# A change to a kernel

A Trainium2 kernel in Tile. Each change is traced through the code before it is run; then its result is given, and at the end why.

## The inputs

From the reference program:

~~~python
D_MODEL = 1024
BATCH = 1
SEQ = 256
DEPTH = 1
CHUNK = 64
MIX_WIDTH = D_MODEL
GLA_HEADS = 4
GLA_DV = (MIX_WIDTH // 2) // GLA_HEADS
GLA_DK = GLA_DV // 2
GLA_GATE_RANK = 16
GLA_GATE_NORM = 16.0
RET_HEADS = 4
RET_DV = (MIX_WIDTH // 2) // RET_HEADS
RET_DK = RET_DV // 2
ROPE_BASE = 10000.0
N_EXPERTS = 32
TOP_K = 4
D_FF = D_MODEL
SWIGLU_ALPHA = 1.702
SWIGLU_LIMIT = 7.0
MOE_BLOCK = 256
LN_EPS = 1e-5
MAX_STREAM_OFFSET = 4096
DEEPNORM_ALPHA = (2.0 * DEPTH) ** 0.25
DEEPNORM_BETA = (8.0 * DEPTH) ** -0.25
PROJ_SIZES = (GLA_HEADS * GLA_DK, GLA_HEADS * GLA_DK, GLA_HEADS * GLA_DV, GLA_HEADS * GLA_DV, GLA_GATE_RANK,
              RET_HEADS * RET_DK, RET_HEADS * RET_DK, RET_HEADS * RET_DV, RET_HEADS * RET_DV)
PROJ_WIDTH = sum(PROJ_SIZES)
VALUE_BLOCKS = (2, 7)
kernel_name = 'hybrid_gla_retention_moe_deepnorm'
_first_inputs = setup_inputs
_narrow_inputs = setup_inputs
~~~

The reference program's inputs, by name, type and shape:

~~~text
x: float32 [1, 256, 1024]
positions: int32 [1, 256]
ln_in_g: float32 [1024]
ln_in_b: float32 [1024]
w_in: float32 [1, 1024, 3088]
gla_gate_w: float32 [1, 16, 256]
gla_gate_b: float32 [1, 256]
gla_norm_g: float32 [1, 128]
ret_norm_g: float32 [1, 512]
ret_norm_b: float32 [1, 512]
w_out: float32 [1, 1024, 1024]
ln1_g: float32 [1, 1024]
ln1_b: float32 [1, 1024]
router_w: float32 [1, 1024, 32]
router_b: float32 [1, 32]
moe_w1: float32 [1, 32, 1024, 2048]
moe_b1: float32 [1, 32, 2048]
moe_w2: float32 [1, 32, 1024, 1024]
moe_b2: float32 [1, 32, 1024]
ln2_g: float32 [1, 1024]
ln2_b: float32 [1, 1024]
~~~

## The kernel

This version passes the check below. Parts that the changes do not touch are left out, as marked.

~~~python
import math
from contextlib import ExitStack
import numpy as np
import concourse.bass as bass
import concourse.tile as tile
from concourse import mybir
from concourse.bass import ds
from concourse.masks import make_identity
from concourse._compat import with_exitstack
F32 = mybir.dt.float32
F32R = mybir.dt.float32r
I32 = mybir.dt.int32
U8 = mybir.dt.uint8
AF = mybir.ActivationFunctionType
ALU = mybir.AluOpType
AX = mybir.AxisListType
P = 128
D = 1024
S = 256
KC = D // P
NT = S // P
CH = 64
NCH = S // CH
E = 32
CAP = 64
EPS = 1e-5
ALPHA = 2.0 ** 0.25
BIG = 3.0e38
SIGM = "sigmoid_and_others"
WARM = 44
NS = 20
WH, WL = 3, 2
EXPLN = "natural_log_exp_and_others"
GIN, BIN, G1, B1, G2, B2, RG, RB, GG, IVF, SGN, NROW = 0, 8, 16, 24, 32, 40, 48, 52, 56, 57, 58, 59
@with_exitstack
def tile_layer(ctx: ExitStack, tc: tile.TileContext, x, positions, rows_d, bc_d, gate_d, w_in, wglr_d,
               w_out, rw_d, router_b, bias_d, moe_w1, moe_w2, out):
    nc = tc.nc
    V, A, G, T = nc.vector, nc.scalar, nc.gpsimd, nc.tensor
    def pool(stack, name, bufs=1, **kw):
        return stack.enter_context(tc.tile_pool(name=name, bufs=bufs, **kw))
    const = pool(ctx, "const")
# ... lines 43 to 45 left out
    hl = pool(late, "hl", side="right")
    def bank(tag, name):
        return psum.tile([P, 512], F32, tag=tag, name=name, bufs=4 if tag == "h" else 2)
    def slot(i, name, dt=F32):
        if i == NS:
            return const.tile([P, 2048], dt, tag="tokA", name=name)
        return slots_pool.tile([P, 2048], dt, tag=f"s{i}", name=name)
    def cut(tl, sizes, kinds):
        res_, at = [], 0
        for n, kd in zip(sizes, kinds):
            v = tl[:, at:at + n]
            at += n
            res_.append(v if kd is None else v.rearrange(kd[0], **kd[1]))
        assert at <= 2048
        return res_
    CT = ("p (c t) -> p c t", dict(c=2))
    def granule(i, src, k, n, name):
        g = slot(i, name).rearrange("p (k n) -> p k n", k=k)
        nc.sync.dma_start(g, src.rearrange("(k p) n -> p k n", p=P))
        return g
    def preload(table, after):
        with tc.issue_after(after.ins):
            A.preload_act_table_set(table)
    xt = const.tile([P, NT, D], F32, name="xt", tag="tokA")
    for t in range(NT):
        nc.sync.dma_start(xt[:, t, :], x[0, t * P:(t + 1) * P, :])
    s19 = slot(19, "misc")
    rotq, rotk, gatew, glrT, scan, upf, rows, w_glr = cut(
        s19, (512, 512, 256, 256, 128, 128, 128, 128),
        (CT, CT, None, None, None, None, None, ("p (k n) -> p k n", dict(k=KC))))
    gatew, glrT = gatew[0:32], glrT[0:32]
    nc.sync.dma_start(rows[:NROW], rows_d)
    nc.sync.dma_start(w_glr, wglr_d.rearrange("p (k n) -> p k n", k=KC))
    wi = w_in[0]
    def w_cols(c0, name, sl):
        return [granule(sl[kh], wi[kh * 512:(kh + 1) * 512, c0:c0 + 512], 4, 512, f"{name}{kh}") for kh in range(2)]
    w_gqk = w_cols(0, "w_gqk", (0, 1))
    s18 = slot(18, "rscore")
    sr, dist, posi = cut(s18, (1536, 256, 256), (("p (b h i) -> p b h i", dict(b=3, h=4)), None, None))
    posi = posi.bitcast(I32)
    nc.sync.dma_start(gatew, gate_d)
    nc.sync.dma_start(posi, positions.to_broadcast([P, S]))
    A.preload_act_table_set(EXPLN)
    ident = const.tile([P, P], F32, name="ident")
    make_identity(nc, ident)
    G.memset(scan, 1.0 / 16.0)
    G.affine_select(out=scan, in_=scan, compare_op=ALU.is_ge, fill=0.0, base=0,
                    pattern=[[1, P]], channel_multiplier=-1)
    G.memset(scan[0:CH, CH:P], 0.0)
    G.memset(upf, 1.0)
    G.affine_select(out=upf, in_=upf, compare_op=ALU.is_gt, fill=0.0, base=0,
                    pattern=[[-1, P]], channel_multiplier=1)
    G.memset(upf[CH:P, 0:CH], 0.0)
    up = const.tile([P, P], U8, name="up")
    G.tensor_copy(up, upf)
    ones = const.tile([P, P], F32, name="ones")
# ... lines 102 to 104 left out
    sg, ang, turns = cut(s17, (1536, 256, 256), (("p (b h i) -> p b h i", dict(b=3, h=4)), None, None))
    G.memset(sg[CH:P, 0:2, :, 0:CH], 0.0)
    seats = const.tile([P, CAP], F32, name="seats")
    G.iota(seats, pattern=[[1, CAP]], base=1, channel_multiplier=0, allow_small_or_imprecise_dtypes=True)
    sel = const.tile([P, E], F32, name="sel")
    G.memset(sel, 0.0)
    for i in range(4):
        G.affine_select(out=sel, in_=sel, compare_op=ALU.not_equal, fill=1.0, base=-32 * i,
                        pattern=[[-1, E]], channel_multiplier=1)
    lx = const.tile([P, NT, E + 4], F32, name="lx")
    G.memset(lx[:, :, E:], BIG)
    warm = bank("y", "warm")
    for _ in range(WARM):
        T.transpose(warm[:, 0:P], ident, ident)
    cols = const.tile([P, NROW], F32, name="cols")
    pc = bank("m", "pc")
    T.transpose(pc[:, :NROW], rows[:NROW], ident[:NROW, :NROW])
    V.tensor_copy(cols, pc[:, :NROW])
    def small(name, n, tag, dt=F32):
        return const.tile([P, n], dt, name=name, tag=f"{tag}{n}", bufs=2)
    def newton(y, w, ve):
        if ve.shape[-1] == 1:
            V.scalar_tensor_tensor(w, y, ve, y, op0=ALU.mult, op1=ALU.mult)
        else:
            V.tensor_mul(w, y, y)
            V.tensor_mul(w, w, ve)
        V.tensor_scalar(w, w, -0.5, 1.5, op0=ALU.mult, op1=ALU.add)
        V.tensor_mul(y, y, w)
    def rstd_act(var, n, name):
        ve, y, w = (small(name + q, n, q) for q in ("_v", "_y", "_w"))
        V.tensor_scalar(ve, var, EPS, None, op0=ALU.add)
        A.activation(y, ve, AF.Ln)
        A.activation(y, y, AF.Exp, scale=-0.5)
        newton(y, w, ve)
        return y
    def rstd_dve(var, n, name):
        ve, y, w = (small(name + q, n, q) for q in ("_v", "_y", "_w"))
        V.tensor_scalar(ve, var, EPS, None, op0=ALU.add)
        V.tensor_scalar(y.bitcast(I32), ve.bitcast(I32), -0.5, 1597463007.0, op0=ALU.mult, op1=ALU.add)
        for _ in range(3):
            newton(y, w, ve)
        return y
    def stats_tiles(name):
        return (const.tile([P, 2, 6], F32, name=name + "_st", tag="lnst", bufs=2),
                const.tile([P, 2], F32, name=name + "_mv", tag="lnmv", bufs=2))
    def split(src, k, n, name, into=None):
        if into is None:
            into = (hl.tile([P, 512], F32R, name=name + "_h", tag="wh", bufs=WH),
                    hl.tile([P, 512], F32R, name=name + "_l", tag="wl", bufs=WL))
        hi, lo = (v.rearrange("p (k n) -> p k n", k=k) for v in into)
        A.activation(hi, src, AF.Copy)
        V.tensor_sub(lo, src, hi.bitcast(F32))
        return hi, lo
    hTh = slot(11, "hTh", F32R).rearrange("p (k t) -> p k t", k=KC)
    hTl = slot(12, "hTl", F32R).rearrange("p (k t) -> p k t", k=KC)
    hT = slot(14, "hT").rearrange("p (k t) -> p k t", k=KC)
    for t in range(NT):
        ts = slice(t * P, (t + 1) * P)
        st, mv = stats_tiles(f"ln0_{t}")
        for i in range(2):
            V.bn_stats(st[:, i, :], xt[:, t, i * 512:(i + 1) * 512])
        V.bn_aggr(mv, st)
        r = rstd_act(mv[:, 1:2], 1, f"ln0_{t}")
        V.tensor_scalar(xt[:, t, :], xt[:, t, :], mv[:, 0:1], r, op0=ALU.subtract, op1=ALU.mult)
        for q in range(2):
            pt = bank("h", f"phT{t}{q}").rearrange("p (k t) -> p k t", k=4)
            for k in range(4):
                c = 4 * q + k
                T.transpose(pt[:, k, :], xt[:, t, c * P:(c + 1) * P], ident)
            for k in range(4):
                c = 4 * q + k
                gs, bs = cols[:, GIN + c:GIN + c + 1], cols[:, BIN + c:BIN + c + 1]
                if q:
                    A.activation(hT[:, c, ts], pt[:, k, :], AF.Identity, bias=bs, scale=gs)
                else:
                    V.tensor_scalar(hT[:, c, ts], pt[:, k, :], gs, bs, op0=ALU.mult, op1=ALU.add)
            cq = slice(4 * q, 4 * q + 4)
            A.activation(hTh[:, cq, ts], hT[:, cq, ts], AF.Copy)
            (V if q else G).tensor_sub(hTl[:, cq, ts], hT[:, cq, ts], hTh[:, cq, ts].bitcast(F32))
    def proj_T(w, name):
        ps = [bank("h", f"p_{name}{j}").rearrange("p (c t) -> p c t", c=2) for j in range(2)]
        for kh in range(2):
            for j in range(2):
                for c in range(2):
                    c0 = j * 256 + c * P
                    hi, lo = split(w[kh][:, :, c0:c0 + P], 4, P, f"{name}{j}{kh}{c}")
                    for k in range(4):
                        for i, (a, b) in enumerate(((hi, hTh), (hi, hTl), (lo, hTh))):
                            T.matmul(ps[j][:, c, :], a[:, k, :], b[:, 4 * kh + k, :],
                                     start=(kh == 0 and c == 0 and k == 0 and i == 0),
                                     stop=(kh == 1 and c == 1 and k == 3 and i == 2), skip_group_check=True)
        return ps
    pq, pk_ = proj_T(w_gqk, "gqk")
    w_rqk = w_cols(1552, "w_rqk", (2, 3))
    s10 = slot(10, "ln_in")
    bg, bb = cut(s10, (D, D), (None, None))
    for v, i in ((bg, 0), (bb, 1)):
        nc.sync.dma_start(v, bc_d[i:i + 1, :].to_broadcast([P, D]))
    w_gv = w_cols(512, "w_gv", (4, 5))
    w_rv = w_cols(2064, "w_rv", (6, 7))
    w_gg = w_cols(1024, "w_gg", (8, 9))
    glr = rows[:, 0:32].rearrange("p (t r) -> p t r", t=NT)
    pglr = [bank("m", f"pglr{t}") for t in range(NT)]
    for t in range(NT):
        for k in range(KC):
            T.matmul(pglr[t][:, 0:16], hT[:, k, t * P:(t + 1) * P], w_glr[:, k, :], start=(k == 0), stop=(k == KC - 1))
        V.tensor_copy(glr[:, t, :], pglr[t][:, 0:16])
    pgT = bank("m", "pgT")
    for t in range(NT):
        T.transpose(pgT[0:16, t * P:(t + 1) * P], glr[:, t, :], ident)
    V.tensor_copy(glrT[0:16, :], pgT[0:16, 0:S])
    s13 = slot(13, "gqk")
    gqT, gkT, dec = cut(s13, (512, 512, 1024), (CT, CT, ("p (h t) -> p h t", dict(h=4))))
    A.activation(gqT, pq, AF.Copy, scale=0.125)
    A.activation(gkT, pk_, AF.Copy)
    res = const.tile([P, NT, D], F32, name="res")
    for t in range(NT):
        G.tensor_mul(res[:, t, :], xt[:, t, :], bg)
        G.tensor_add(res[:, t, :], res[:, t, :], bb)
    pz = bank("m", "pz").rearrange("p (t c) -> p t c", t=NT)
    for t in range(NT):
        T.matmul(pz[:, t, :], glrT[:, t * P:(t + 1) * P], gatew, start=True, stop=True)
    la, lm, raw, swp = cut(hl.tile([P, 2048], F32, name="logs", tag="oTh"), (512,) * 4, (CT,) * 4)
    bT, eb, enb, edb = cut(hl.tile([P, 2048], F32, name="decays", tag="oTl"), (512,) * 4, (CT,) * 4)
    A.activation(la, pz, AF.Abs)
    V.tensor_scalar(lm, pz, 0.0, None, op0=ALU.min)
    A.activation(la, la, AF.Exp, scale=-1.0)
    A.activation(la, la, AF.Ln, bias=1.0)
    V.tensor_sub(la, lm, la)
    pb = bank("m", "pb").rearrange("p (c t) -> p c t", c=2)
    for c in range(2):
        for t in range(NT):
            T.matmul(pb[:, c, t * P:(t + 1) * P], la[:, t, c * P:(c + 1) * P], scan, start=True, stop=True)
    V.tensor_copy(bT, pb)
    A.activation(eb, bT, AF.Exp)
    A.activation(enb, bT, AF.Exp, scale=-1.0)
    b4 = bT.rearrange("p c (n s) -> p (c n) s", s=CH)
    V.tensor_sub(edb.rearrange("p c (n s) -> p (c n) s", s=CH),
                 b4[:, :, CH - 1:CH].to_broadcast([P, 2 * NCH, CH]), b4)
    last_exp = A.activation(edb, edb, AF.Exp)
    qe, qn, ke, kn = cut(slot(14, "gfac"), (512,) * 4, (CT,) * 4)
    kd, ka, kx, qx, sin, cos = cut(slot(15, "gcross"), (512, 512, 256, 256, 256, 256), (CT, CT, CT, CT, None, None))
    V.tensor_mul(qe, gqT, eb)
    G.tensor_mul(qn, gqT, enb)
    V.tensor_mul(kn, gkT, enb)
    G.tensor_mul(ke, gkT, eb)
    V.tensor_mul(kd, gkT, edb)
    ka4, kd4, kn4 = (v.rearrange("p c (n s) -> p (c n) s", s=CH) for v in (ka, kd, kn))
    G.tensor_copy(ka4[:, 0::2, :], kd4[:, 0::2, :])
    G.tensor_copy(ka4[:, 1::2, :], kn4[:, 1::2, :])
    for c in range(2):
        V.tensor_scalar(kx[:, c, 0:CH], kd[:, c, 0:CH], eb[:, c, 2 * CH - 1:2 * CH], None, op0=ALU.mult)
        V.tensor_scalar(qx[:, c, CH:P], qe[:, c, P + CH:S], eb[:, c, 3 * CH - 1:3 * CH], None, op0=ALU.mult)
    G.tensor_copy(kx[:, :, CH:P], kd[:, :, CH:P])
    G.tensor_copy(qx[:, :, 0:CH], qe[:, :, P:P + CH])
    lg = [math.log1p(-2.0 ** (-5.0 - h)) for h in range(4)]
    G.iota(dist, pattern=[[1, S]], base=0, channel_multiplier=-1, allow_small_or_imprecise_dtypes=True)
    A.activation(dist, dist, AF.Abs)
    for h in range(4):
        A.activation(dec[:, h, :], dist, AF.Exp, scale=lg[h])
    G.memset(dec[CH:P, :, 0:CH], 0.0)
    G.tensor_copy(turns, posi)
    V.tensor_scalar(ang, turns, cols[:, IVF:IVF + 1], None, op0=ALU.mult)
    MAGIC = 12582912.0
    V.tensor_scalar(turns, ang, 1.0 / (2.0 * math.pi), MAGIC, op0=ALU.mult, op1=ALU.add)
    V.tensor_scalar(turns, turns, -MAGIC, None, op0=ALU.add)
    c1 = 6.28125
    c2 = float(np.round((2 * math.pi - c1) * 2.0 ** 20) / 2.0 ** 20)
    c3 = 2 * math.pi - c1 - c2
    for c in (c1, c2, c3):
        V.scalar_tensor_tensor(ang, turns, -c, ang, op0=ALU.mult, op1=ALU.add)
    V.tensor_scalar(ang, ang, 3.1415925, -3.1415925, op0=ALU.min, op1=ALU.max)
    with tc.issue_after(last_exp.ins):
        A.activation(sin, ang, AF.Sin, scale=cols[:, SGN:SGN + 1])
        last_sin = A.activation(cos, ang, AF.Sin, scale=0.5)
    V.tensor_mul(cos, cos, cos)
    V.tensor_scalar(cos, cos, -2.0, 1.0, op0=ALU.mult, op1=ALU.add)
    preload(SIGM, last_sin)
    for j, pr in enumerate(proj_T(w_rqk, "rqk")):
        sc_ = 1.0 if j == 0 else 0.125
        A.activation(raw, pr, AF.Copy, scale=sc_)
        for q in range(4):
            A.activation(swp[32 * q:32 * q + 32], pr[32 * (q ^ 1):32 * (q ^ 1) + 32], AF.Copy, scale=sc_)
        rot = rotk if j else rotq
        V.tensor_mul(rot, raw, cos[:, None, :].to_broadcast([P, 2, S]))
        G.tensor_mul(swp, swp, sin[:, None, :].to_broadcast([P, 2, S]))
        V.tensor_add(rot, rot, swp)
    vals = cut(slot(16, "vals"), (1024, 1024), (("p (t n) -> p t n", dict(t=NT)),) * 2)
    def values(w, v, name):
        pv = [bank("h", f"p_{name}{t}") for t in range(NT)]
        for k in range(KC):
            hi, lo = split(w[k // 4][:, k % 4:k % 4 + 1, :], 1, 512, f"{name}{k}")
            for t in range(NT):
                ts = slice(t * P, (t + 1) * P)
                for i, (a, b) in enumerate(((hTh, hi), (hTl, hi), (hTh, lo))):
                    T.matmul(pv[t], a[:, k, ts], b[:, 0, :], start=(k == 0 and i == 0), stop=(k == KC - 1 and i == 2))
        for t in range(NT):
            A.activation(v[:, t, :], pv[t], AF.Copy)
    gv, rv = vals
    values(w_gv, gv, "gv")
    w_rg = w_cols(2576, "w_rg", (0, 1))
    half = [slice(0, CH), slice(CH, P)]
    los = [bank("y", f"lo{par}").rearrange("p (n c i) -> p n c i", n=2, c=2) for par in range(2)]
    his = [bank("m", f"hi{par}").rearrange("p (n c i) -> p n c i", n=2, c=2) for par in range(2)]
# ... lines 309 to 346 left out
    o = const.tile([P, NT, 8, P], F32, name="o", tag="tokA")
# ... lines 348 to 376 left out
    s19 = slot(19, "misc2")
# ... lines 378 to 381 left out
    rbt = const.tile([P, E], F32, name="rbt")
# ... lines 383 to 385 left out
    rws = const.tile([P, 2, E], F32, name="rws")
    V.tensor_reduce(rws[:, 0, :], rwg.rearrange("p k e -> p e k"), axis=AX.X, op=ALU.add)
    V.tensor_reduce(rws[:, 1, :], rwb.rearrange("p k e -> p e k"), axis=AX.X, op=ALU.add)
    cs = const.tile([P, E], F32, name="cs")
    c0 = const.tile([P, E], F32, name="c0")
# ... lines 391 to 396 left out
    G.affine_select(out=upto, in_=upto, compare_op=ALU.is_ge, fill=0.0, base=0,
                    pattern=[[1, P]], channel_multiplier=-1)
    oTh = hl.tile([P, 2048], F32R, name="oTh").rearrange("p (c t) -> p c t", c=8)
    oTl = hl.tile([P, 2048], F32R, name="oTl").rearrange("p (c t) -> p c t", c=8)
# ... lines 401 to 422 left out
    def mix_unit(kk, n, parts, t):
        ts = slice(t * P, (t + 1) * P)
        for i, (a, b) in enumerate(((oTh, 0), (oTl, 0), (oTh, 1))):
            T.matmul(pm[t][n], a[:, kk, ts], parts[b][:, 0, :], start=(kk == 0 and i == 0), stop=(kk == 7 and i == 2))
    held = {}
# ... lines 428 to 442 left out
    mask = const.tile([P, NT, E], F32, name="mask")
    gate = const.tile([P, NT, E], F32, name="gate")
    pos = const.tile([P, NT, E], F32, name="pos")
    top = const.tile([P, NT, 8], F32, name="top")
# ... lines 447 to 467 left out
        V.scalar_tensor_tensor(lt, cs, nmr, c0, op0=ALU.mult, op1=ALU.add)
# ... lines 469 to 480 left out
    late.close()
    mp = pool(ctx, "mp", side="right", reuse_waits="tile")
    bt = mp.tile([P, 2, 512], F32, name="bt")
    nc.sync.dma_start(bt, bias_d.rearrange("p (a n) -> p a n", a=2))
    def finish_routing():
# ... lines 486 to 488 left out
        most = const.tile([1, 1], F32, name="most")
        mosti = const.tile([1, 1], I32, name="mosti")
# ... lines 491 to 501 left out
    def one_hot(pos2, name):
        hot = mp.tile([P, NT, P], F32, name="hot" + name, tag="hot", bufs=2)
        for t in range(NT):
            V.tensor_tensor(hot[:, t, :].rearrange("p (e s) -> p e s", e=2),
                            seats[:, None, :].to_broadcast([P, 2, CAP]),
                            pos2[:, t, :, None].to_broadcast([P, 2, CAP]), op=ALU.is_equal)
        return hot
    def gather(hot, name):
        xg = mp.tile([P, KC, P], F32, name="xg" + name, tag="xg")
# ... lines 511 to 521 left out
        return xg
    def pair_product(ps, lhs, k, ws, first, last=False):
        for i in range(2):
            T.matmul(ps[i * CAP:(i + 1) * CAP, :], lhs[:, k, i * CAP:(i + 1) * CAP], ws[i],
                     start=first, stop=last, skip_group_check=True)
    def add_bias(ps, bsel, nb, at=0):
        r = slice(32 * (nb % 4), 32 * (nb % 4) + 32)
        T.matmul(ps, bsel[r, :], bt[r, nb // 4, at:at + ps.shape[-1]], start=False, stop=False, skip_group_check=True,
                 tile_position=(32 * (nb % 4), 0))
    def hidden(xg, sel2, load, name, mid=None):
        bsel = mp.tile([P, P], F32, name="bsel" + name, tag="bsel")
        G.tensor_copy(bsel.rearrange("p (e s) -> p e s", e=2), sel2[:, :, None].to_broadcast([P, 2, CAP]))
        blocks = (0, 2, 1, 3)
        ps = [bank("h", f"ph{name}{b}") for b in blocks]
        for k in range(KC):
            ws = [load("w1", i, k) for i in range(2)]
            for j, b in enumerate(blocks):
                pair_product(ps[j], xg, k, [w[:, b * 512:(b + 1) * 512] for w in ws], k == 0, k == KC - 1)
                if k == 4:
                    add_bias(ps[j], bsel, b)
        if mid:
            mid()
        aT = mp.tile([P, KC, P], F32, name="aT" + name, tag="aT")
        for hf in range(2):
            pglu, plin = ps[2 * hf:2 * hf + 2]
            glu = mp.tile([P, 512], F32, name=f"glu{name}{hf}", tag="glu", bufs=2)
            V.tensor_scalar(glu, pglu, 7.0, None, op0=ALU.min)
            A.activation(pglu, glu, AF.Sigmoid, scale=1.702)
            V.tensor_mul(glu, glu, pglu)
            V.tensor_scalar(plin, plin, 7.0, -7.0, op0=ALU.min, op1=ALU.max)
            V.scalar_tensor_tensor(glu, plin, 1.0, glu, op0=ALU.add, op1=ALU.mult)
            pa = bank("y", f"pa{name}{hf}").rearrange("p (k s) -> p k s", k=4)
            for k in range(4):
                T.transpose(pa[:, k, :], glu[:, k * P:(k + 1) * P], ident)
            A.activation(aT[:, hf * 4:hf * 4 + 4, :], pa, AF.Copy)
        return aT, bsel
    def outputs(aT, bsel, load, name):
        y = mp.tile([P, D], F32, name="y" + name, tag="y")
        py = [bank("y", f"py{name}{n}") for n in range(2)]
        for g in range(4):
            ws = [load("w2", i, g) for i in range(2)]
            for k in range(2):
                for n in range(2):
                    pair_product(py[n], aT, 2 * g + k, [w.rearrange("p (k n) -> p k n", k=2)[:, k, n * 512:(n + 1) * 512] for w in ws],
                                 g == 0 and k == 0, g == 3 and k == 1)
                    if g == 2 and k == 0:
                        add_bias(py[n], bsel, 4 + n)
        for n in range(2):
            A.activation(y[:, n * 512:(n + 1) * 512], py[n], AF.Copy)
        return y
    def gated(hot, gate2, name):
        hog = mp.tile([P, NT, P], F32, name="hog" + name, tag="hog")
        for t in range(NT):
            h_ = hot[:, t, :].rearrange("p (e s) -> p e s", e=2)
            G.tensor_tensor(hog[:, t, :].rearrange("p (e s) -> p e s", e=2), h_,
                            gate2[:, t, :, None].to_broadcast([P, 2, CAP]), op=ALU.mult)
        pg_ = bank("m", "pg" + name).rearrange("p (t s) -> p t s", t=4)
        for t in range(NT):
            T.transpose(pg_[:, t, :], hog[:, t, :], ident)
        gT = mp.tile([P, NT, P], F32, name="gT" + name, tag="gT")
        A.activation(gT, pg_[:, 0:NT, :], AF.Copy)
        return gT
    def spread(c_, n, tag, name):
        ps = bank(tag, name)
        for k in range(4):
            dg = mp.tile([P, P], F32, name=f"dg{name}{k}", tag="dg", bufs=2)
            G.tensor_scalar(dg, ident, cols[:, c_ + 4 * n + k:c_ + 4 * n + k + 1], None, op0=ALU.mult)
            T.matmul(ps[:, k * P:(k + 1) * P], ones, dg, start=True, stop=True)
        return ps
    st2 = const.tile([P, NT, 4, 6], F32, name="st2")
    mv2 = const.tile([P, NT, 2], F32, name="mv2")
    def scatter(y, gT, at, n, name, stats=False):
        for t in range(NT):
            po = bank("m", f"po{name}{at}{t}")
            T.matmul(po[:, 0:n], gT[:, t, :], y[:, at:at + n], start=True, stop=True)
            V.tensor_add(acc[:, t, at:at + n], acc[:, t, at:at + n], po[:, 0:n])
            if stats:
                for c in range(at, at + n, 256):
                    V.bn_stats(st2[:, t, c // 256, :], acc[:, t, c:c + 256])
    order = [5, 14, 15, 17, 6, 7, 13, 16, 18, 8, 9, NS, 0, 1, 11, 12, 2, 10, 4, 3, 19]
    seq = [0]
    def next_slot():
        i = seq[0]
        seq[0] += 1
        if i < len(order):
            return order[i]
        return [s_ for s_ in order if s_ != NS][(i - len(order)) % NS]
    NP = E // 2
    hots, xgs = {}, {}
    def begin(p):
        hots[p] = one_hot(pos[:, :, 2 * p:2 * p + 2], f"_{p}")
        xgs[p] = gather(hots[p], f"_{p}")
    begin(0)
    mosti = finish_routing()
    acc = None
    gb2 = None
    for p in range(NP):
        nm = f"_{p}"
        gT = gated(hots[p], gate[:, :, 2 * p:2 * p + 2], nm)
        def load(what, i, g):
            w = slot(next_slot(), f"{what}{nm}{i}_{g}")
            if what == "w1":
                nc.sync.dma_start(w, moe_w1[0, 2 * p + i][g * P:(g + 1) * P, :])
            else:
                nc.sync.dma_start(w.rearrange("p (k n) -> p k n", k=2),
                                  moe_w2[0, 2 * p + i][g * 2 * P:(g + 1) * 2 * P, :].rearrange("(k p) n -> p k n", p=P))
            return w
        aT, bsel = hidden(xgs[p], sel[:, 2 * p:2 * p + 2], load, nm, mid=(lambda: begin(p + 1)) if p + 1 < NP else None)
        if p == 0:
            acc = const.tile([P, NT, D], F32, name="acc", tag="tokA")
            for n in range(2):
                ns = slice(n * 512, (n + 1) * 512)
                pg1, pb1 = spread(G1, n, "m", f"g1{n}"), spread(B1, n, "m", f"b1{n}")
                for t in range(NT):
                    V.scalar_tensor_tensor(acc[:, t, ns], res[:, t, ns], ALPHA, pg1, op0=ALU.mult, op1=ALU.mult)
                    V.scalar_tensor_tensor(acc[:, t, ns], pb1, ALPHA, acc[:, t, ns], op0=ALU.mult, op1=ALU.add)
        if p + 1 < NP:
            y = outputs(aT, bsel, load, nm)
            for n in range(2):
                scatter(y, gT, n * 512, 512, nm)
            continue
        y = mp.tile([P, D], F32, name="y" + nm, tag="y")
        py = bank("y", "py_last0")
        for kh in range(2):
            ws = []
            for i in range(2):
                w = slot(next_slot(), f"w2{nm}{i}_0{kh}").rearrange("p (k n) -> p k n", k=4)
                nc.sync.dma_start(w, moe_w2[0, 2 * p + i][kh * 512:(kh + 1) * 512, 0:512].rearrange("(k p) n -> p k n", p=P))
                ws.append(w)
            for k in range(4):
                pair_product(py, aT, 4 * kh + k, [w[:, k, :] for w in ws], kh == 0 and k == 0, kh == 1 and k == 3)
            if kh == 0:
                add_bias(py, bsel, 4)
        A.activation(y[:, 0:512], py, AF.Copy)
        for q in range(2):
            at = 512 + 256 * q
            py = bank("y" if q == 0 else "h", f"py_last{q + 1}")[:, 0:256]
            ws = [slot(next_slot(), f"w2{nm}{i}_1{q}").rearrange("p (k n) -> p k n", k=8) for i in range(2)]
            m = 8 if q == 0 else 2
            for kq in range(0, 8, m):
                for i in range(2):
                    nc.sync.dma_start(ws[i][:, kq:kq + m, :], moe_w2[0, 2 * p + i][kq * P:(kq + m) * P, at:at + 256]
                                      .rearrange("(k p) n -> p k n", p=P))
            for k in range(8):
                pair_product(py, aT, k, [w[:, k, :] for w in ws], k == 0, k == 7)
                if k == 0:
                    add_bias(py, bsel, 5, 256 * q)
            if q == 0:
                scatter(y, gT, 0, 512, nm, stats=True)
                kept = next_slot()
                gb2 = slot(kept, "gb2").rearrange("p (a n) -> p a n", a=2)
                for n in range(2):
                    for a, c_ in enumerate((G2, B2)):
                        A.activation(gb2[:, a, n * 512:(n + 1) * 512], spread(c_, n, "h", f"gb2{a}{n}"), AF.Copy)
            A.activation(y[:, at:at + 256], py, AF.Copy)
            scatter(y, gT, at, 256, nm, stats=True)
    count = nc.values_load(mosti[0:1, 0:1], min_val=0, max_val=S)
    w1r = moe_w1[0].rearrange("e d n -> (e d) n")
    w2r = moe_w2[0].rearrange("e d n -> (e d) n")
    free = [s_ for s_ in order if s_ not in (NS, kept)]
    with tc.If(count > CAP):
        for r in range(1, S // CAP):
            V.tensor_scalar(pos, pos, -float(CAP), None, op0=ALU.add)
            with tc.For_i(0, NP, 1) as p:
                nm = f"_r{r}"
                hot = one_hot(pos[:, :, 0:2], nm)
                xg = gather(hot, nm)
                gT = gated(hot, gate[:, :, 0:2], nm)
                at_ = [0]
                def load(what, i, g):
                    w = slot(free[at_[0] % len(free)], f"{what}{nm}{i}_{g}")
                    at_[0] += 1
                    if what == "w1":
                        nc.sync.dma_start(w, w1r[ds(p * (2 * D) + (i * D + g * P), P), :])
                    else:
                        nc.sync.dma_start(w.rearrange("p (k n) -> p k n", k=2),
                                          w2r[ds(p * (2 * D) + (i * D + g * 2 * P), 2 * P), :].rearrange("(k p) n -> p k n", p=P))
                    return w
# ... lines 700 to 703 left out
                for tl in (pos, gate, sel):
                    tmp = mp.tile([P, NT, E], F32, name="turn", tag="turn")
# ... lines 706 to 709 left out
        for t in range(NT):
            for c in range(4):
                V.bn_stats(st2[:, t, c, :], acc[:, t, c * 256:(c + 1) * 256])
    for t in range(NT):
        V.bn_aggr(mv2[:, t, :], st2[:, t])
    r = rstd_dve(mv2[:, :, 1], 2, "ln2")
    nmr = small("nmr2", 1, "nmr")
    V.scalar_tensor_tensor(nmr, mv2[:, 1, 0:1], -1.0, r[:, 1:2], op0=ALU.mult, op1=ALU.mult)
    for t, n in ((1, 0), (0, 0), (0, 1), (1, 1)):
        ns = slice(n * 512, (n + 1) * 512)
        a, g_, b_ = acc[:, t, ns], gb2[:, 0, ns], gb2[:, 1, ns]
        if (t, n) == (1, 0):
            A.activation(a, a, AF.Identity, bias=nmr, scale=r[:, 1:2])
# ... lines 723 to 728 left out
_OUT = (1, S, D)
def _laid_out(i):
    f = np.float32
    inv_freq = f(1) / (f(10000) ** np.linspace(0, 1, 32, dtype=f))
    rows = np.concatenate([np.asarray(v).reshape(-1) for v in (
        i['ln_in_g'], i['ln_in_b'], i['ln1_g'], i['ln1_b'], i['ln2_g'], i['ln2_b'], i['ret_norm_g'], i['ret_norm_b'], i['gla_norm_g'],
        np.tile(inv_freq, 4), np.tile(np.repeat(f([-1, 1]), 32), 2))]).reshape(NROW, P)
# ... lines 736 to 740 left out
    bias = np.zeros((P, 2, 512), f)
# ... lines 742 to 748 left out
def kernel(**inputs):
# ... lines 750 to 753 left out
    for name, a in _laid_out(inputs).items():
        a = np.ascontiguousarray(a)
        arrays[f"in_{name}_dram"] = a
        args.append(nc.dram_tensor(f"in_{name}_dram", a.shape, mybir.dt.from_np(a.dtype), kind="ExternalInput").ap())
    args.append(nc.dram_tensor("out_0_dram", _OUT, F32, kind="ExternalOutput").ap())
# ... lines 759 to 763 left out
~~~

## The check

Each version is built for the chip and then run in the instruction-level simulator with its race detector on. The run must end, and the outputs must be finite and agree with the reference within bounds. A version can fail by a data race, a semaphore race, a deadlock, NaN or inf, wrong values, a read of memory that it has not written, or a refusal by the build. The simulator fills memory that was never written with NaN and refuses most reads of bytes that still belong to an earlier tile. Tile gives a tile its slot at its first write; tiles of one tag take their slots in the order in which the code first writes them, while other ready work may be reordered; a deadlock over slots is found when the kernel is built. The race detector takes semaphore waits and drains, with what follows from them, as order. Queue order serves between TensorE's matmuls and transposes, except in the row-tile case below; on another engine it does not order a compute instruction's write after an earlier compute instruction's read, whatever the distance. It also counts as data races, when nothing orders them, two engines on one PSUM bank and 32-partition quadrant, reads included; two matmuls from different row tiles of one tiling mode into one bank and quadrant; and two Pool instructions in which different Q7 cores both read or both write the same 16 partitions, the cores being counted from each operand's start partition. A wait on an engine's compute instruction covers its earlier compute instructions. Most reads of SBUF or PSUM bytes last written under another tensor's name are refused, padding included.

## Change 1, to the kernel above

~~~diff
--- before.py
+++ after.py
@@ -27,7 +27,7 @@
 ALPHA = 2.0 ** 0.25
 BIG = 3.0e38
 SIGM = "sigmoid_and_others"
-WARM = 44
+WARM, WARM2 = 44, 16
 NS = 20
 WH, WL = 3, 2
 EXPLN = "natural_log_exp_and_others"
@@ -75,16 +75,16 @@
         (CT, CT, None, None, None, None, None, ("p (k n) -> p k n", dict(k=KC))))
     gatew, glrT = gatew[0:32], glrT[0:32]
     nc.sync.dma_start(rows[:NROW], rows_d)
-    nc.sync.dma_start(w_glr, wglr_d.rearrange("p (k n) -> p k n", k=KC))
+    s18 = slot(18, "rscore")
+    sr, dist, posi = cut(s18, (1536, 256, 256), (("p (b h i) -> p b h i", dict(b=3, h=4)), None, None))
+    posi = posi.bitcast(I32)
+    nc.sync.dma_start(posi, positions.to_broadcast([P, S]))
     wi = w_in[0]
     def w_cols(c0, name, sl):
         return [granule(sl[kh], wi[kh * 512:(kh + 1) * 512, c0:c0 + 512], 4, 512, f"{name}{kh}") for kh in range(2)]
     w_gqk = w_cols(0, "w_gqk", (0, 1))
-    s18 = slot(18, "rscore")
-    sr, dist, posi = cut(s18, (1536, 256, 256), (("p (b h i) -> p b h i", dict(b=3, h=4)), None, None))
-    posi = posi.bitcast(I32)
+    nc.sync.dma_start(w_glr, wglr_d.rearrange("p (k n) -> p k n", k=KC))
     nc.sync.dma_start(gatew, gate_d)
-    nc.sync.dma_start(posi, positions.to_broadcast([P, S]))
     A.preload_act_table_set(EXPLN)
     ident = const.tile([P, P], F32, name="ident")
     make_identity(nc, ident)
@@ -113,13 +113,15 @@
                         pattern=[[-1, E]], channel_multiplier=1)
     lx = const.tile([P, NT, E + 4], F32, name="lx")
     G.memset(lx[:, :, E:], BIG)
-    warm = bank("y", "warm")
-    for _ in range(WARM):
-        T.transpose(warm[:, 0:P], ident, ident)
     cols = const.tile([P, NROW], F32, name="cols")
     pc = bank("m", "pc")
     T.transpose(pc[:, :NROW], rows[:NROW], ident[:NROW, :NROW])
     V.tensor_copy(cols, pc[:, :NROW])
+    warm = bank("y", "warm")
+    def keep_warm(n):
+        for _ in range(n):
+            T.transpose(warm[:, 0:P], ident, ident)
+    keep_warm(WARM)
     def small(name, n, tag, dt=F32):
         return const.tile([P, n], dt, name=name, tag=f"{tag}{n}", bufs=2)
     def newton(y, w, ve):
@@ -158,29 +160,34 @@
     hTh = slot(11, "hTh", F32R).rearrange("p (k t) -> p k t", k=KC)
     hTl = slot(12, "hTl", F32R).rearrange("p (k t) -> p k t", k=KC)
     hT = slot(14, "hT").rearrange("p (k t) -> p k t", k=KC)
-    for t in range(NT):
-        ts = slice(t * P, (t + 1) * P)
+    pts = {}
+    for t in range(NT):
         st, mv = stats_tiles(f"ln0_{t}")
         for i in range(2):
             V.bn_stats(st[:, i, :], xt[:, t, i * 512:(i + 1) * 512])
         V.bn_aggr(mv, st)
         r = rstd_act(mv[:, 1:2], 1, f"ln0_{t}")
         V.tensor_scalar(xt[:, t, :], xt[:, t, :], mv[:, 0:1], r, op0=ALU.subtract, op1=ALU.mult)
+    for t in range(NT):
         for q in range(2):
-            pt = bank("h", f"phT{t}{q}").rearrange("p (k t) -> p k t", k=4)
+            pts[t, q] = bank("h", f"phT{t}{q}").rearrange("p (k t) -> p k t", k=4)
             for k in range(4):
                 c = 4 * q + k
-                T.transpose(pt[:, k, :], xt[:, t, c * P:(c + 1) * P], ident)
-            for k in range(4):
-                c = 4 * q + k
+                last_tr = T.transpose(pts[t, q][:, k, :], xt[:, t, c * P:(c + 1) * P], ident)
+    with tc.issue_after(last_tr.ins):
+        keep_warm(WARM2)
+    for q in range(2):
+        cq = slice(4 * q, 4 * q + 4)
+        for t in range(NT):
+            ts = slice(t * P, (t + 1) * P)
+            for c in range(4 * q, 4 * q + 4):
                 gs, bs = cols[:, GIN + c:GIN + c + 1], cols[:, BIN + c:BIN + c + 1]
                 if q:
-                    A.activation(hT[:, c, ts], pt[:, k, :], AF.Identity, bias=bs, scale=gs)
+                    A.activation(hT[:, c, ts], pts[t, q][:, c % 4, :], AF.Identity, bias=bs, scale=gs)
                 else:
-                    V.tensor_scalar(hT[:, c, ts], pt[:, k, :], gs, bs, op0=ALU.mult, op1=ALU.add)
-            cq = slice(4 * q, 4 * q + 4)
-            A.activation(hTh[:, cq, ts], hT[:, cq, ts], AF.Copy)
-            (V if q else G).tensor_sub(hTl[:, cq, ts], hT[:, cq, ts], hTh[:, cq, ts].bitcast(F32))
+                    V.tensor_scalar(hT[:, c, ts], pts[t, q][:, c % 4, :], gs, bs, op0=ALU.mult, op1=ALU.add)
+            last_h = A.activation(hTh[:, cq, ts], hT[:, cq, ts], AF.Copy)
+            last_l = (V if t else G).tensor_sub(hTl[:, cq, ts], hT[:, cq, ts], hTh[:, cq, ts].bitcast(F32))
     def proj_T(w, name):
         ps = [bank("h", f"p_{name}{j}").rearrange("p (c t) -> p c t", c=2) for j in range(2)]
         for kh in range(2):
@@ -203,6 +210,42 @@
     w_gv = w_cols(512, "w_gv", (4, 5))
     w_rv = w_cols(2064, "w_rv", (6, 7))
     w_gg = w_cols(1024, "w_gg", (8, 9))
+    logs = hl.tile([P, 2048], F32, name="logs", tag="oTh")
+    la, lm, raw, swp = cut(logs, (512,) * 4, (CT,) * 4)
+    kd, ka, kx, qx, sin, cos = cut(slot(15, "gcross"), (512, 512, 256, 256, 256, 256), (CT, CT, CT, CT, None, None))
+    G.tensor_copy(turns, posi)
+    with tc.issue_after(last_l.ins):
+        V.tensor_scalar(ang, turns, cols[:, IVF:IVF + 1], None, op0=ALU.mult)
+    MAGIC = 12582912.0
+    V.tensor_scalar(turns, ang, 1.0 / (2.0 * math.pi), MAGIC, op0=ALU.mult, op1=ALU.add)
+    V.tensor_scalar(turns, turns, -MAGIC, None, op0=ALU.add)
+    c1 = 6.28125
+    c2 = float(np.round((2 * math.pi - c1) * 2.0 ** 20) / 2.0 ** 20)
+    c3 = 2 * math.pi - c1 - c2
+    for c in (c1, c2, c3):
+        V.scalar_tensor_tensor(ang, turns, -c, ang, op0=ALU.mult, op1=ALU.add)
+    V.tensor_scalar(ang, ang, 3.1415925, -3.1415925, op0=ALU.min, op1=ALU.max)
+    with tc.issue_after(last_h.ins):
+        A.activation(sin, ang, AF.Sin, scale=cols[:, SGN:SGN + 1])
+        last_sin = A.activation(cos, ang, AF.Sin, scale=0.5)
+    V.tensor_mul(cos, cos, cos)
+    V.tensor_scalar(cos, cos, -2.0, 1.0, op0=ALU.mult, op1=ALU.add)
+    preload(EXPLN, last_sin)
+    s13 = slot(13, "gqk")
+    gqT, gkT, dec = cut(s13, (512, 512, 1024), (CT, CT, ("p (h t) -> p h t", dict(h=4))))
+    A.activation(gqT, pq, AF.Copy, scale=0.125)
+    A.activation(gkT, pk_, AF.Copy)
+    lg = [math.log1p(-2.0 ** (-5.0 - h)) for h in range(4)]
+    G.iota(dist, pattern=[[1, S]], base=0, channel_multiplier=-1, allow_small_or_imprecise_dtypes=True)
+    with tc.issue_after(last_sin.ins):
+        A.activation(dist, dist, AF.Abs)
+        for h in range(4):
+            A.activation(dec[:, h, :], dist, AF.Exp, scale=lg[h])
+    G.memset(dec[CH:P, :, 0:CH], 0.0)
+    res = const.tile([P, NT, D], F32, name="res")
+    for t in range(NT):
+        G.tensor_mul(res[:, t, :], xt[:, t, :], bg)
+        G.tensor_add(res[:, t, :], res[:, t, :], bb)
     glr = rows[:, 0:32].rearrange("p (t r) -> p t r", t=NT)
     pglr = [bank("m", f"pglr{t}") for t in range(NT)]
     for t in range(NT):
@@ -213,23 +256,24 @@
     for t in range(NT):
         T.transpose(pgT[0:16, t * P:(t + 1) * P], glr[:, t, :], ident)
     V.tensor_copy(glrT[0:16, :], pgT[0:16, 0:S])
-    s13 = slot(13, "gqk")
-    gqT, gkT, dec = cut(s13, (512, 512, 1024), (CT, CT, ("p (h t) -> p h t", dict(h=4))))
-    A.activation(gqT, pq, AF.Copy, scale=0.125)
-    A.activation(gkT, pk_, AF.Copy)
-    res = const.tile([P, NT, D], F32, name="res")
-    for t in range(NT):
-        G.tensor_mul(res[:, t, :], xt[:, t, :], bg)
-        G.tensor_add(res[:, t, :], res[:, t, :], bb)
+    for j, pr in enumerate(proj_T(w_rqk, "rqk")):
+        sc_ = 1.0 if j == 0 else 0.125
+        A.activation(raw, pr, AF.Copy, scale=sc_)
+        for q in range(4):
+            A.activation(swp[32 * q:32 * q + 32], pr[32 * (q ^ 1):32 * (q ^ 1) + 32], AF.Copy, scale=sc_)
+        rot = rotk if j else rotq
+        V.tensor_mul(rot, raw, cos[:, None, :].to_broadcast([P, 2, S]))
+        G.tensor_mul(swp, swp, sin[:, None, :].to_broadcast([P, 2, S]))
+        V.tensor_add(rot, rot, swp)
     pz = bank("m", "pz").rearrange("p (t c) -> p t c", t=NT)
     for t in range(NT):
         T.matmul(pz[:, t, :], glrT[:, t * P:(t + 1) * P], gatew, start=True, stop=True)
-    la, lm, raw, swp = cut(hl.tile([P, 2048], F32, name="logs", tag="oTh"), (512,) * 4, (CT,) * 4)
     bT, eb, enb, edb = cut(hl.tile([P, 2048], F32, name="decays", tag="oTl"), (512,) * 4, (CT,) * 4)
-    A.activation(la, pz, AF.Abs)
     V.tensor_scalar(lm, pz, 0.0, None, op0=ALU.min)
-    A.activation(la, la, AF.Exp, scale=-1.0)
-    A.activation(la, la, AF.Ln, bias=1.0)
+    with tc.issue_after(last_sin.ins):
+        A.activation(la, pz, AF.Abs)
+        A.activation(la, la, AF.Exp, scale=-1.0)
+        A.activation(la, la, AF.Ln, bias=1.0)
     V.tensor_sub(la, lm, la)
     pb = bank("m", "pb").rearrange("p (c t) -> p c t", c=2)
     for c in range(2):
@@ -243,7 +287,6 @@
                  b4[:, :, CH - 1:CH].to_broadcast([P, 2 * NCH, CH]), b4)
     last_exp = A.activation(edb, edb, AF.Exp)
     qe, qn, ke, kn = cut(slot(14, "gfac"), (512,) * 4, (CT,) * 4)
-    kd, ka, kx, qx, sin, cos = cut(slot(15, "gcross"), (512, 512, 256, 256, 256, 256), (CT, CT, CT, CT, None, None))
     V.tensor_mul(qe, gqT, eb)
     G.tensor_mul(qn, gqT, enb)
     V.tensor_mul(kn, gkT, enb)
@@ -257,38 +300,6 @@
         V.tensor_scalar(qx[:, c, CH:P], qe[:, c, P + CH:S], eb[:, c, 3 * CH - 1:3 * CH], None, op0=ALU.mult)
     G.tensor_copy(kx[:, :, CH:P], kd[:, :, CH:P])
     G.tensor_copy(qx[:, :, 0:CH], qe[:, :, P:P + CH])
-    lg = [math.log1p(-2.0 ** (-5.0 - h)) for h in range(4)]
-    G.iota(dist, pattern=[[1, S]], base=0, channel_multiplier=-1, allow_small_or_imprecise_dtypes=True)
-    A.activation(dist, dist, AF.Abs)
-    for h in range(4):
-        A.activation(dec[:, h, :], dist, AF.Exp, scale=lg[h])
-    G.memset(dec[CH:P, :, 0:CH], 0.0)
-    G.tensor_copy(turns, posi)
-    V.tensor_scalar(ang, turns, cols[:, IVF:IVF + 1], None, op0=ALU.mult)
-    MAGIC = 12582912.0
-    V.tensor_scalar(turns, ang, 1.0 / (2.0 * math.pi), MAGIC, op0=ALU.mult, op1=ALU.add)
-    V.tensor_scalar(turns, turns, -MAGIC, None, op0=ALU.add)
-    c1 = 6.28125
-    c2 = float(np.round((2 * math.pi - c1) * 2.0 ** 20) / 2.0 ** 20)
-    c3 = 2 * math.pi - c1 - c2
-    for c in (c1, c2, c3):
-        V.scalar_tensor_tensor(ang, turns, -c, ang, op0=ALU.mult, op1=ALU.add)
-    V.tensor_scalar(ang, ang, 3.1415925, -3.1415925, op0=ALU.min, op1=ALU.max)
-    with tc.issue_after(last_exp.ins):
-        A.activation(sin, ang, AF.Sin, scale=cols[:, SGN:SGN + 1])
-        last_sin = A.activation(cos, ang, AF.Sin, scale=0.5)
-    V.tensor_mul(cos, cos, cos)
-    V.tensor_scalar(cos, cos, -2.0, 1.0, op0=ALU.mult, op1=ALU.add)
-    preload(SIGM, last_sin)
-    for j, pr in enumerate(proj_T(w_rqk, "rqk")):
-        sc_ = 1.0 if j == 0 else 0.125
-        A.activation(raw, pr, AF.Copy, scale=sc_)
-        for q in range(4):
-            A.activation(swp[32 * q:32 * q + 32], pr[32 * (q ^ 1):32 * (q ^ 1) + 32], AF.Copy, scale=sc_)
-        rot = rotk if j else rotq
-        V.tensor_mul(rot, raw, cos[:, None, :].to_broadcast([P, 2, S]))
-        G.tensor_mul(swp, swp, sin[:, None, :].to_broadcast([P, 2, S]))
-        V.tensor_add(rot, rot, swp)
     vals = cut(slot(16, "vals"), (1024, 1024), (("p (t n) -> p t n", dict(t=NT)),) * 2)
     def values(w, v, name):
         pv = [bank("h", f"p_{name}{t}") for t in range(NT)]
@@ -299,9 +310,12 @@
                 for i, (a, b) in enumerate(((hTh, hi), (hTl, hi), (hTh, lo))):
                     T.matmul(pv[t], a[:, k, ts], b[:, 0, :], start=(k == 0 and i == 0), stop=(k == KC - 1 and i == 2))
         for t in range(NT):
-            A.activation(v[:, t, :], pv[t], AF.Copy)
+            done = A.activation(v[:, t, :], pv[t], AF.Copy)
+        return done
     gv, rv = vals
-    values(w_gv, gv, "gv")
+    gv_done = values(w_gv, gv, "gv")
+    with tc.issue_after(last_exp.ins):
+        preload(SIGM, gv_done)
     w_rg = w_cols(2576, "w_rg", (0, 1))
     half = [slice(0, CH), slice(CH, P)]
     los = [bank("y", f"lo{par}").rearrange("p (n c i) -> p n c i", n=2, c=2) for par in range(2)]
@@ -528,9 +542,12 @@
         r = slice(32 * (nb % 4), 32 * (nb % 4) + 32)
         T.matmul(ps, bsel[r, :], bt[r, nb // 4, at:at + ps.shape[-1]], start=False, stop=False, skip_group_check=True,
                  tile_position=(32 * (nb % 4), 0))
-    def hidden(xg, sel2, load, name, mid=None):
+    def selector(sel2, name):
         bsel = mp.tile([P, P], F32, name="bsel" + name, tag="bsel")
         G.tensor_copy(bsel.rearrange("p (e s) -> p e s", e=2), sel2[:, :, None].to_broadcast([P, 2, CAP]))
+        return bsel
+    def hidden(xg, sel2, load, name, mid=None):
+        bsel = selector(sel2, name)
         blocks = (0, 2, 1, 3)
         ps = [bank("h", f"ph{name}{b}") for b in blocks]
         for k in range(KC):
@@ -543,18 +560,21 @@
             mid()
         aT = mp.tile([P, KC, P], F32, name="aT" + name, tag="aT")
         for hf in range(2):
-            pglu, plin = ps[2 * hf:2 * hf + 2]
+            activate(aT, hf, ps[2 * hf:2 * hf + 2], name)
+        return aT, bsel
+    def activate(aT, hf, ps, name):
+        if True:
+            pglu, plin = ps
             glu = mp.tile([P, 512], F32, name=f"glu{name}{hf}", tag="glu", bufs=2)
             V.tensor_scalar(glu, pglu, 7.0, None, op0=ALU.min)
-            A.activation(pglu, glu, AF.Sigmoid, scale=1.702)
+            sig = A.activation(pglu, glu, AF.Sigmoid, scale=1.702)
             V.tensor_mul(glu, glu, pglu)
             V.tensor_scalar(plin, plin, 7.0, -7.0, op0=ALU.min, op1=ALU.max)
             V.scalar_tensor_tensor(glu, plin, 1.0, glu, op0=ALU.add, op1=ALU.mult)
             pa = bank("y", f"pa{name}{hf}").rearrange("p (k s) -> p k s", k=4)
             for k in range(4):
                 T.transpose(pa[:, k, :], glu[:, k * P:(k + 1) * P], ident)
-            A.activation(aT[:, hf * 4:hf * 4 + 4, :], pa, AF.Copy)
-        return aT, bsel
+            return A.activation(aT[:, hf * 4:hf * 4 + 4, :], pa, AF.Copy), sig
     def outputs(aT, bsel, load, name):
         y = mp.tile([P, D], F32, name="y" + name, tag="y")
         py = [bank("y", f"py{name}{n}") for n in range(2)]
@@ -599,13 +619,16 @@
                 for c in range(at, at + n, 256):
                     V.bn_stats(st2[:, t, c // 256, :], acc[:, t, c:c + 256])
     order = [5, 14, 15, 17, 6, 7, 13, 16, 18, 8, 9, NS, 0, 1, 11, 12, 2, 10, 4, 3, 19]
+    ring = [s_ for s_ in order if s_ != NS]
     seq = [0]
+    kept = None
     def next_slot():
-        i = seq[0]
-        seq[0] += 1
-        if i < len(order):
-            return order[i]
-        return [s_ for s_ in order if s_ != NS][(i - len(order)) % NS]
+        while True:
+            i = seq[0]
+            seq[0] += 1
+            s_ = order[i] if i < len(order) else ring[(i - len(order)) % NS]
+            if s_ != kept:
+                return s_
     NP = E // 2
     hots, xgs = {}, {}
     def begin(p):
@@ -626,7 +649,8 @@
                 nc.sync.dma_start(w.rearrange("p (k n) -> p k n", k=2),
                                   moe_w2[0, 2 * p + i][g * 2 * P:(g + 1) * 2 * P, :].rearrange("(k p) n -> p k n", p=P))
             return w
-        aT, bsel = hidden(xgs[p], sel[:, 2 * p:2 * p + 2], load, nm, mid=(lambda: begin(p + 1)) if p + 1 < NP else None)
+        if p + 1 < NP:
+            aT, bsel = hidden(xgs[p], sel[:, 2 * p:2 * p + 2], load, nm, mid=lambda: begin(p + 1))
         if p == 0:
             acc = const.tile([P, NT, D], F32, name="acc", tag="tokA")
             for n in range(2):
@@ -640,18 +664,32 @@
             for n in range(2):
                 scatter(y, gT, n * 512, 512, nm)
             continue
+        kept = next_slot()
+        gb2 = slot(kept, "gb2").rearrange("p (a n) -> p a n", a=2)
+        for n in range(2):
+            for a, c_ in enumerate((G2, B2)):
+                A.activation(gb2[:, a, n * 512:(n + 1) * 512], spread(c_, n, "y", f"gb2{a}{n}"), AF.Copy)
+        def block(ps, lhs, w, c_, nb, nm):
+            for kh in range(2):
+                ws = []
+                for i in range(2):
+                    wt = slot(next_slot(), f"{nm}{i}{kh}").rearrange("p (k n) -> p k n", k=4)
+                    nc.sync.dma_start(wt, w[0, 2 * p + i][kh * 512:(kh + 1) * 512, c_:c_ + 512].rearrange("(k p) n -> p k n", p=P))
+                    ws.append(wt)
+                for k in range(4):
+                    pair_product(ps, lhs, 4 * kh + k, [w_[:, k, :] for w_ in ws], kh == 0 and k == 0, kh == 1 and k == 3)
+                if kh == 0:
+                    add_bias(ps, bsel, nb)
+        bsel = selector(sel[:, 2 * p:2 * p + 2], nm)
+        aT = mp.tile([P, KC, P], F32, name="aT" + nm, tag="aT")
+        for hf in range(2):
+            ps = [bank("h", f"ph{nm}{hf}{j}") for j in range(2)]
+            for j in range(2):
+                block(ps[j], xgs[p], moe_w1, j * D + hf * 512, 2 * j + hf, f"w1{nm}{hf}{j}")
+            activate(aT, hf, ps, nm)
         y = mp.tile([P, D], F32, name="y" + nm, tag="y")
         py = bank("y", "py_last0")
-        for kh in range(2):
-            ws = []
-            for i in range(2):
-                w = slot(next_slot(), f"w2{nm}{i}_0{kh}").rearrange("p (k n) -> p k n", k=4)
-                nc.sync.dma_start(w, moe_w2[0, 2 * p + i][kh * 512:(kh + 1) * 512, 0:512].rearrange("(k p) n -> p k n", p=P))
-                ws.append(w)
-            for k in range(4):
-                pair_product(py, aT, 4 * kh + k, [w[:, k, :] for w in ws], kh == 0 and k == 0, kh == 1 and k == 3)
-            if kh == 0:
-                add_bias(py, bsel, 4)
+        block(py, aT, moe_w2, 0, 4, f"w2{nm}")
         A.activation(y[:, 0:512], py, AF.Copy)
         for q in range(2):
             at = 512 + 256 * q
@@ -668,17 +706,12 @@
                     add_bias(py, bsel, 5, 256 * q)
             if q == 0:
                 scatter(y, gT, 0, 512, nm, stats=True)
-                kept = next_slot()
-                gb2 = slot(kept, "gb2").rearrange("p (a n) -> p a n", a=2)
-                for n in range(2):
-                    for a, c_ in enumerate((G2, B2)):
-                        A.activation(gb2[:, a, n * 512:(n + 1) * 512], spread(c_, n, "h", f"gb2{a}{n}"), AF.Copy)
             A.activation(y[:, at:at + 256], py, AF.Copy)
             scatter(y, gT, at, 256, nm, stats=True)
     count = nc.values_load(mosti[0:1, 0:1], min_val=0, max_val=S)
     w1r = moe_w1[0].rearrange("e d n -> (e d) n")
     w2r = moe_w2[0].rearrange("e d n -> (e d) n")
-    free = [s_ for s_ in order if s_ not in (NS, kept)]
+    free = [s_ for s_ in ring if s_ != kept]
     with tc.If(count > CAP):
         for r in range(1, S // CAP):
             V.tensor_scalar(pos, pos, -float(CAP), None, op0=ALU.add)
@@ -710,9 +743,15 @@
         for t in range(NT):
             for c in range(4):
                 V.bn_stats(st2[:, t, c, :], acc[:, t, c * 256:(c + 1) * 256])
+    A.preload_act_table_set(EXPLN)
     for t in range(NT):
         V.bn_aggr(mv2[:, t, :], st2[:, t])
-    r = rstd_dve(mv2[:, :, 1], 2, "ln2")
+    ve, r = small("ln2_v", 2, "_v"), small("ln2_y", 2, "_y")
+    V.tensor_scalar(ve, mv2[:, :, 1], EPS, None, op0=ALU.add)
+    A.activation(r, ve, AF.Ln)
+    A.activation(r, r, AF.Exp, scale=-0.5)
+    for t in (1, 0):
+        newton(r[:, t:t + 1], small(f"ln2_w{t}", 1, "_w"), ve[:, t:t + 1])
     nmr = small("nmr2", 1, "nmr")
     V.scalar_tensor_tensor(nmr, mv2[:, 1, 0:1], -1.0, r[:, 1:2], op0=ALU.mult, op1=ALU.mult)
     for t, n in ((1, 0), (0, 0), (0, 1), (1, 1)):
~~~

### Trace

**Step 1. Hunks in order.**
- `WARM2 = 16` is added.
- DMA order changes: `posi` (slot 18) comes before `w_gqk`, and `w_glr` after it.
- `pc`/`cols` move before the warm transposes. `warm` (tag "y") gets a second group.
- Layer norm is split into stats for both t, then 8+8 transposes into four "h" banks, then evacuation by q, then t. `tensor_sub` goes to V for t=1 and G for t=0.
- The rotary angles, `dist`, `dec`, `res`, and `logs`/`gcross` allocations move up. `proj_T(w_rqk)` moves before `pz`.
- Table preloads: EXPLN after `last_sin`; SIGM after `gv_done` and `last_exp`.
- `selector` and `activate` are factored out; `next_slot` skips `kept`.
- Last pair: `gb2` is built first on "y" banks, and `block` computes w1 by quarter and the first w2 half.
- The tail uses Ln/Exp and one Newton step.

**Step 2. Warm bank.** Tag "y" has 2 buffers. `warm` is written 44 times, then 16 more under `issue_after(last_tr.ins)`. `last_tr` is a T instruction, depending on `xt`, `ident` and the "h" banks, none of which needs `warm`'s release. The next "y" tiles are `los`, later in code. Nobody reads `warm`, and all its writers are full-array transposes on TensorE, where queue order serves. No cycle.

**Step 3. Four live "h" banks.** First writes: (0,0), (0,1), (1,0), (1,1), which is exactly 4 buffers. Evacuation indices: q=0, c=0..3 reads `pts[t,0][:, c % 4]`, k=0..3; q=1, c=4..7 reads k=0..3 of `pts[t,1]`. The last transpose (t=1,q=1) needs no evacuated bank. `proj_T` gqk then needs buffers freed by evacuations, which read only `pts` and `cols` and write `hT`. Each bank has its own evacuators, none waiting on a later bank.

**Step 4. Small tiles.** Are `r` and `mv` of t=0 overwritten by t=1? Tags `_v1`, `_y1`, `_w1`, lnst and lnmv have `bufs=2` and two tiles are made; the `xt` normalisation is in the same loop body. Safe.

**Step 5. Hi/lo split.** All four (q,t) pairs are covered: `cq` spans 0:4 and 4:8, `ts` 0:128 and 128:256. The lo reads `hTh` written just before, a cross-engine dependence that Tile synchronises. The final `last_l` is (q=1,t=1), so V; `last_h` is A.

**Step 6. Moved trigonometry.** `turns` is written by G from `posi`, whose DMA is issued earlier under the same slot 18 tile. `ang` is a V instruction edged after `last_l`, matching engines. `cols` is written from `pc`. `sin`/`cos` are A instructions after `last_h`. Could the edges close a loop? `last_h` needs hT only; `last_sin` needs `ang`; `dist` and `la` follow `last_sin`; nothing before `last_h` reads sin, dec or la. No loop. `dist` [1792 excluded] is columns 1536:1792 and `posi` 1792:2048, disjoint.

**Step 7. rqk before pz.** `raw` and `swp` are columns 1024:2048 of `logs`, allocated above; `la`, `lm` are the other half. `rotq`, `rotk` live in slot 19, disjoint from `rows` and `glrT`. `sin`, `cos` in `gcross` occupy 1536:2048, while kd, ka, kx, qx are below. Tag "oTh" still sees logs first, then the later oTh. Tag "m" order stays pc, pglr0, pglr1, pgT, pz, pb. `wh`/`wl` order stays gqk, rqk, gv in both write and matmul order. The weights of rqk are DMAed before their split.

**Step 8. Name `c1`, `c0`, `kept`.** `c` and `c1..c3` are plain Python values used where defined. `kept` is assigned in `tile_layer`, the scope enclosing `next_slot`, so the closure sees the new value.

**Step 9. Activation tables.** Could Exp run with Sin's set active? The Trainium skill (ScalarE: Activation LUTs) states that a back-end pass places a load before each activation needing one; the preloads are placement hints. Exps for `dec` and `la` are edged after `last_sin`, while `eb` depends on `la`. SIGM waits on both `last_exp` and `gv_done`. The final preload stands after the If in the code, under no `issue_after`.

**Step 10. Slot ring by hand.** Pairs 0..14 take 24 slots each: indices 0..359. `kept` takes index 360: (360-21)%20=19, `ring[19]`=19. Its previous occupant is index 340, a w1 chunk of pair 14, read in `hidden(14)`. Then 16 w1 slots take ring 0..15 and w2 takes ring 16, 17, 18; ring position 19 gives slot 19, skipped, so the fourth is ring 0 = slot 5. Its occupant was the first w1 tile of pair 15, already consumed. The q tiles take ring 1..4. `gb2` is never displaced, and `free` excludes 19. The middle trip p=7 is the old formula since `kept` is None.

**Step 11. Last-pair block.** Columns `j*D + hf*512`: (hf0,j0)=0, (hf0,j1)=1024, (hf1,j0)=512, (hf1,j1)=1536. These are blocks 0,2,1,3, and bias `2*j+hf` gives 0,2,1,3, as before. K chunk `4*kh+k` runs 0..7 over rows kh*512 + k*128. Start only at 0, stop only at 7; the bias comes between with start False. The bias's K=32 row tile is the only 32-row tile into its bank, and the others are full-row matmuls. `block(py, aT, moe_w2, 0, 4, ...)` equals the removed code.

**Step 12. Bank order at the end.** "y": py_14 pair, four `spread`, pa×2, py_last0, py_last1. Each spread is evacuated by A at once, so two buffers suffice. "h": four for w1, then py_last2, after `activate` frees hf0. `activate` returns after its `for k`, so all four transposes are issued and aT is wholly written before w2. `xg_15` was begun in mid of pair 14. `bsel`, `aT`, `y` single buffers are reused only after pair 14's last readers, none of which waits on pair 15.

**Step 13. Tail.** `ve` and `r` are [P,2], written before reading. `newton` on [P,1] slices takes the scalar branch: w=(y·ve)·y, then y·(1.5−0.5w). Ln and Exp seed y near 1/sqrt, and one step removes the table error. t=1 and t=0 use two `_w1` tiles. Both columns of r are finished through tracked dependences. Stats for all four quarters remain via `scatter(..., stats=True)`.

**Step 14. Left out.** The lines between 309 and 480, `gather`, `finish_routing` and the If's call to `hidden` are not printed; its signature and return are unchanged.

**Step 15. Weighing.** No fault followed. The riskiest new access is the long-lived `gb2` in slot 19 during all of pair 15, closed by `if s_ != kept`. Next is the nested `issue_after` around `preload`, whose two edges both point backward on A. The forecast is a pass.

Verdict before the run: it passes the check (chance of passing: 86 in 100).

### Result

The version passed the check.

## Why change 1 passed

A near version deadlocked:

~~~text
DeadlockException: Deadlock detected!
Tile w2_1511_5504 (needed by I-5505, InstDMACopy from kernel.py::674) is waiting for a slot of tag 's19' of pool 'slots' (bufs=1); all of that tag's slots are held by gb2_5299.
If the tiles on a line above must be live at the same time, raise bufs= for their tag or give some of them another tag.
  line 795, in kernel: with tile.TileContext(nc) as tc:
~~~

From that version to this one:

~~~diff
--- before.py
+++ after.py
@@ -620,11 +620,14 @@
                     V.bn_stats(st2[:, t, c // 256, :], acc[:, t, c:c + 256])
     order = [5, 14, 15, 17, 6, 7, 13, 16, 18, 8, 9, NS, 0, 1, 11, 12, 2, 10, 4, 3, 19]
+    ring = [s_ for s_ in order if s_ != NS]
     seq = [0]
+    kept = None
     def next_slot():
-        i = seq[0]
-        seq[0] += 1
-        if i < len(order):
-            return order[i]
-        return [s_ for s_ in order if s_ != NS][(i - len(order)) % NS]
+        while True:
+            i = seq[0]
+            seq[0] += 1
+            s_ = order[i] if i < len(order) else ring[(i - len(order)) % NS]
+            if s_ != kept:
+                return s_
     NP = E // 2
     hots, xgs = {}, {}
@@ -709,5 +712,5 @@
     w1r = moe_w1[0].rearrange("e d n -> (e d) n")
     w2r = moe_w2[0].rearrange("e d n -> (e d) n")
-    free = [s_ for s_ in order if s_ not in (NS, kept)]
+    free = [s_ for s_ in ring if s_ != kept]
     with tc.If(count > CAP):
         for r in range(1, S // CAP):
~~~

The riskiest place is `gb2`, now created before the last pair's weights and read only in the final normalisation of `acc`. Pairs 0 to 14 consume indices 0 to 359, so `kept = next_slot()` takes index 360: (360 − 21) % 20 = 19, and `ring[19]` is slot 19. The four w1 `block` calls then take sixteen slots, ring positions 0 to 15. The first w2 `block` needs four more: positions 16, 17, 18 and 19. The last of these is slot 19 again, while `gb2` still holds it. Here `if s_ != kept: return s_` steps past it to position 0, slot 5, whose w1 tile has readers that come earlier.

The near version lacks that test. Its message names `w2_1511_5504` waiting for tag `s19`, held by `gb2_5299`. In `f"{nm}{i}{kh}"` with `nm` equal to `w2_15`, that is i = 1, kh = 1, exactly the fourth w2 tile. The wait cannot end: `gb2` is released after its last readers, those readers need the finished `acc`, and `acc` needs this weight tile. With `bufs=1` per slot tag, the build finds the cycle. The message supplies the slot rule; the printed code supplies the count.

On a chip. No chip run of this version is shown, and a pass in the simulator leaves that open.

The trace in hindsight. The forecast was right, and Step 10 decided it. Its recount holds: index 360 gives slot 19, the previous occupant is index 340 in pair 14, w1 takes ring positions 0 to 15, the fourth w2 tile skips slot 19 for slot 5, and the q tiles take positions 1 to 4. Step 8 supplied the needed closure fact about `kept`.

Step 14 is false in saying the lines between 309 and 480 "are not printed": several are, among them `o = const.tile(` and `mix_unit`; only parts are left out. The claims about later users in that region rest partly on left-out lines. The pass settles, for the simulator, the doubts about the nested `issue_after`, the early `logs` tile and the single Newton step.

To carry over. When a long-lived tile is moved ahead of more allocations from a rotating set of single-buffer tags, count the rotation up to the tile's last reader and check that the picker skips its tag.
